# A change to a kernel

A Trainium2 kernel in raw Bass. Each change is traced through the code before it is run; then its result is given, and at the end why.

## The inputs

From the reference program:

~~~python
D_MODEL = 1024
BATCH = 1
SEQ = 512
DEPTH = 1
DEC_BATCH = 8
DEC_SEQ = 4
PAST_LEN = 2048
PAGE_SIZE = 128
H_A = 8
NOPE_DIM = 64
ROPE_DIM = 32
V_DIM = 64
Q_LORA = 768
KV_LORA = 256
MLA_THETA = 10000.0
H_B = 8
HD_B = 64
ROT_B = HD_B // 4
ROPE_THETA = 500000.0
DILATIONS = ((128, 1), (512, 4), (2048, 16))
WIN_MAX = 2048
BAND_BLOCK = 128
Q_BLOCK = 128
D_FF = -(-8 * D_MODEL // (3 * 256)) * 256
PLE_DIM = 256
EPS = 1e-6
NEG_INF = -1e30
B_WIDTH = H_B * HD_B
_A_END = Q_LORA + KV_LORA + ROPE_DIM
SPLIT_POINTS = (Q_LORA, Q_LORA + KV_LORA, _A_END, _A_END + B_WIDTH, _A_END + 2 * B_WIDTH)
IN_WIDTH = _A_END + 3 * B_WIDTH
MIX_WIDTH = H_A * V_DIM + H_B * HD_B
kernel_name = 'hybrid_mla_dilated_swa_decoder_step'
_drawn_inputs = setup_inputs
def setup_inputs(seed: int = 0) -> dict:
    key = jax.random.key(seed)
    keys = list(jax.random.split(key, 40))
    f32 = jnp.float32
    def nrm(shape, scale=1.0):
        return jax.random.normal(keys.pop(), shape, f32) * scale
    def gain(n):
        return 1.0 + 0.05 * jax.random.normal(keys.pop(), (DEPTH, n), f32)
    def dense(i, o):
        return nrm((DEPTH, i, o), i ** -0.5)
    n_pages = PAST_LEN // PAGE_SIZE
    n_used = DEC_BATCH * n_pages
    n_pool = n_used + max(1, n_used // 4)
    win_buf = min(WIN_MAX, PAST_LEN)
    page_table = jax.random.permutation(keys.pop(), n_pool)[:n_used].reshape(DEC_BATCH, n_pages).astype(jnp.int32)
    return {
        'x_prompt': nrm((BATCH, SEQ, D_MODEL)),
        'x_sample': nrm((DEC_BATCH, DEC_SEQ, D_MODEL)),
        'cache_latent': nrm((DEPTH, n_pool, PAGE_SIZE, KV_LORA)),
        'cache_krope': nrm((DEPTH, n_pool, PAGE_SIZE, ROPE_DIM)),
        'cache_swa_k': nrm((DEPTH, DEC_BATCH, win_buf, H_B, HD_B)),
        'cache_swa_v': nrm((DEPTH, DEC_BATCH, win_buf, H_B, HD_B)),
        'page_table': page_table,
        'p_prompt': nrm((DEPTH, BATCH, SEQ, PLE_DIM)),
        'p_sample': nrm((DEPTH, DEC_BATCH, DEC_SEQ, PLE_DIM)),
        'g_attn': gain(D_MODEL),
        'w_in': dense(D_MODEL, IN_WIDTH),
        'g_qa': gain(Q_LORA),
        'w_qb': dense(Q_LORA, H_A * (NOPE_DIM + ROPE_DIM)),
        'g_kva': gain(KV_LORA),
        'w_kvb': dense(KV_LORA, H_A * (NOPE_DIM + V_DIM)),
        'g_qn': gain(NOPE_DIM),
        'g_qr': gain(ROPE_DIM),
        'g_kn': gain(NOPE_DIM),
        'g_kr': gain(ROPE_DIM),
        'g_qs': gain(HD_B),
        'g_ks': gain(HD_B),
        'g_oa': gain(H_A * V_DIM),
        'g_ob': gain(B_WIDTH),
        'w_o': dense(MIX_WIDTH, D_MODEL),
        'g_ffn': gain(D_MODEL),
        'w_gate': dense(D_MODEL, D_FF),
        'w_up': dense(D_MODEL, D_FF),
        'w_down': dense(D_FF, D_MODEL),
        'g_ple': gain(D_MODEL),
        'w_ple_gate': dense(D_MODEL, D_MODEL),
        'b_ple_gate': nrm((DEPTH, D_MODEL), 0.02),
        'w_ple_proj': dense(PLE_DIM, D_MODEL),
    }
def setup_inputs(seed=0):
    import zlib
    import numpy as np
    out = dict(_drawn_inputs(seed))
    spreads = {}
    factors = {'g_qr': 5.034, 'g_kn': 2.971, 'g_ple': 8.0, 'b_ple_gate': 52.78}
    for name, (base, spread) in spreads.items():
        noise = np.random.default_rng([zlib.crc32(name.encode()), seed]).standard_normal(out[name].shape)
        drawn = base * np.exp(spread * noise) if base else spread * noise
        out[name] = __import__('jax').numpy.asarray(drawn.astype(out[name].dtype))
    for name, factor in factors.items():
        out[name] = (out[name] * factor).astype(out[name].dtype)
    return out
~~~

## The kernel

This version passes the check below. Parts that the changes do not touch are left out, as marked.

~~~python
from contextlib import ExitStack
import concourse.bass as bass
from concourse import mybir
F32 = mybir.dt.float32
F32R = mybir.dt.float32r
I32 = mybir.dt.int32
ACT = mybir.ActivationFunctionType
ALU = mybir.AluOpType
AX = mybir.AxisListType
MAX_ALL = bass.bass_isa.ReduceOp.max
P = 128
D = 1024
KD = D // P
NP_ = 512
NB, NQ = 8, 4
NS = NB * NQ
T = NP_ + NS
HT = T // 2
H = 8
NOPE, ROPE, HQ = 64, 32, 96
QL, KVL = 768, 256
KQ, KC = QL // P, KVL // P
DFF = 2816
KF = DFF // P
HD = 64
HP = H // 2
# ... lines 27 to 29 left out
EPS = 1e-6
NEG = -1e30
SC_A = HQ ** -0.5
SC_B = HD ** -0.5
NIN = 21
NU = 17
U_LAT, U_KR, U_QS, U_KS, U_VS, U_SP = 6, 8, 9, 13, 17, 23
# ... lines 37 to 50 left out
C_ONE, C_RS, C_RQ, C_ID, C_Z = (i * P for i in range(5))
C_MA = 5 * P
# ... lines 53 to 58 left out
C_MN = C_SQ + T
C_MX = C_MN + NB * 32
C_W, W_ROW = C_MN, 32
C_MW = C_MN + H * P
# ... lines 63 to 71 stand in the diff
W_DN = W_GU + 2 * HALVES[0]
W_GU2 = W_DN + KD
W_DN2 = W_GU2 + 2 * HALVES[1]
W_PL = W_DN2 + KD
def build(nc, x, cst, gains, win, wqb, wk, wv, wkt, wo, wgu, wdn, wdn2, wpl, plt, pgt, pgl, ck, cv, pt,
          y, o_lat, o_kr, o_ks, o_vs, o_ck, o_cv):
    with ExitStack() as ctx:
# ... lines 79 to 86 left out
        def sb(name, shape, dt=F32):
            n = 1
            for x in shape[1:]:
                n *= x
            return at(name, shape, room(n), dt)
        def sem(name):
            return ctx.enter_context(nc.semaphore(name))
        hT = sb("hT", [P, KD, T])
# ... lines 95 to 102 left out
        QN, QR = aT[:, 0:HP, :], uT[:, U_SP:U_SP + 2, :]
# ... lines 104 to 115 left out
        KN = kv2[:, 0:2048].rearrange("p (t n) -> p t n", n=512)
        vB = kv2[:, 2048:4096].rearrange("p (t n) -> p t n", n=512)
# ... lines 118 to 120 left out
        vNew = sb("vNew", [P, 512])
# ... lines 122 to 126 left out
        C = sb("C", [P, NC_])
        G = sb("G", [P, NG])
# ... lines 129 to 131 left out
        R = sb("R", [P, 2, T])
        tmp = sb("tmp", [P, 2, T])
# ... lines 134 to 142 left out
        ET = big[:, RING * PGW:RING * PGW + S_ALL].rearrange("p (t c) -> p t c", c=32)
        tf = tmp[:, :, :].rearrange("p a n -> p (a n)")
        qaAll = tf[:, 0:512].rearrange("p (b c) -> p b c", b=NB)
# ... lines 146 to 152 stand in the diff
        sNew = sb("sNew", [NS, 2, NB * 32])
        mNew = sb("mNew", [P, 2, NB])
        mr, m2, nm, den, rec = (sb(n, [P, 2]) for n in ("rowmax", "rowmax2", "negmax", "den", "recip"))
        mX = sb("mX", [P, 2, 4])
        warm = sb("warm", [P, 1])
        st = sb("st", [P, 3, 4, 2])
        ptab = sb("ptab", [1, NB * NPG], I32)
        ps = [ctx.enter_context(nc.psum_tensor(f"ps{i}", [P, 2, 512], F32)) for i in range(4)]
        s_x = [sem(f"x_in{k}") for k in range(KD // 2)]
        s_c, s_c2, s_g, s_wk, s_wkt, s_plt, s_pt = (sem(n) for n in (
            "const_in", "tables_in", "gains_in", "wkv_in", "wkt_in", "plt_in", "ptab_in"))
        w_in_ = [sem(f"w_in{i}") for i in range(2)]
        w_hi, w_lo = sem("w_hi"), sem("w_lo")
        n_tmp, n_hi, n_lo = sem("norm_tmp"), sem("norm_hi"), sem("norm_lo")
        h_tmp, h_hi, h_lo, pl_hi, pl_lo = (sem(n) for n in ("hid_tmp", "hid_hi", "hid_lo", "plt_hi", "plt_lo"))
        cq_hi, cq_lo = sem("cq_hi"), sem("cq_lo")
        wk_hi, wk_lo, p_hi, p_lo = (sem(n) for n in ("wk_hi", "wk_lo", "page_hi", "page_lo"))
        w_used = sem("unit_done")
        n_acc, n_clr = sem("squares_added"), sem("squares_cleared")
        n_rc, n_bc = sem("norm_reciprocal"), sem("norm_spread")
        n_sq, n_squ, n_rt, n_out, n_rot, n_nc, n_rope = (sem(n) for n in (
            "norm_sq", "norm_summed", "norm_root", "norm_out", "rot_mm", "rope_cos", "rope_out"))
        vs_mm, vs_ev, in_ev, qb_ev, k_mm, k_ev, v_mm, v_ev = (sem(n) for n in (
            "vs_mm", "vs_ev", "in_ev", "qb_ev", "k_mm", "k_ev", "v_mm", "v_ev"))
        tn_mm, tn_ev, kn_sq, kn_ss = (sem(n) for n in ("latnew_mm", "latnew_ev", "knew_sq", "knew_ssq"))
        n_rr, kn_q, kn_s = sem("rot_read"), sem("keys_sq"), sem("keys_summed")
        p_nr = sem("new_scores_read")
        a_s, a_sm, a_e, a_p, a_t, a_tc, a_pv, a_o, a_nm = (sem(n) for n in (
            "att_scores", "att_max", "att_exp", "att_recip_spread", "att_turned", "att_turned_sb", "att_pv", "att_out",
            "att_negmax"))
        dve = sem("dve_chain")
        p_read = sem("prep_read")
        p_qg, p_ab, p_all = (sem(n) for n in ("prep_qg", "prep_absorb_mm", "prep_all"))
        q_ab, p_new, p_nw, z_new, k_raw, k_sq, k_ss, k_rt = (sem(n) for n in (
            "queries_laid", "new_scores_mm", "new_scores", "new_rows_cleared", "kraw_mm", "kraw_sq", "kraw_ssq", "key_root"))
        m_sc, w_sc, m_sub, w_max, m_x, m_mx, m_nm, m_e, m_et = (sem(n) for n in (
            "mla_scores", "win_scores", "mla_scores_read", "win_scores_read", "rowmax_masked", "max_mm", "max_read",
            "exp", "exp_turned"))
        w_pv, m_pv, m_dn, m_rc, m_on, m_tt, w_o, m_o = (sem(n) for n in (
            "win_pv", "mla_pv", "den_mm", "den_recip", "out_scaled", "out_turned", "win_out", "mla_out"))
# ... lines 193 to 198 stand in the diff
        out_c, out_s, out_y = sem("copies_out"), sem("states_out"), sem("y_out")
        def cm(off, rows=slice(0, P), n=P):
            return C[rows, off:off + n]
        FULL, MID = slice(0, P), slice(NOPE, HQ)
        groups = []
        def group(tiles, gain, n=None, z=None, w=T, rope=None, split=None, acc=False, nr=2, wcol=None, late=False):
            groups.append(dict(src=tiles, dst=tiles, rows=FULL, n=n, gain=gain, z=z, w=w, rope=rope, split=split, acc=acc,
                               nr=nr, wcol=wcol, late=late))
            return len(groups) - 1
# ... lines 208 to 214 stand in the diff
        g_ks = [group([uT[:, U_KS + i, :]], G_KS, z=Z_64, rope=rope_b, wcol=C_W + (HP + i) * P) for i in range(HP)]
        g_cq = group([None] * KQ, None, z=Z_CQ, nr=0)
        g_qr = [group([QR[:, i, :]], G_QR, z=Z_32, rope=rope_a, nr=4, wcol=C_X + i * P) for i in range(2)]
        g_qn = [group([QN[:, i, :]], G_QN, z=Z_64, wcol=C_W + (HP + i) * P) for i in range(HP)]
        g_oa = group([aT[:, k, :] for k in range(HP)], G_OA, H * HD, split=(oHi, oLo))
        g_ob = group([aT[:, HP + k, :] for k in range(HP)], G_OB, H * HD, split=(oHi[:, HP:KD, :], oLo[:, HP:KD, :]))
        g_f = group([hT[:, k, :] for k in range(KD)], G_FFN, D, split=a_split, acc=True, late=True)
        g_p = group([hT[:, k, :] for k in range(KD)], G_PLE, D, split=a_split, acc=True, late=True)
        g_kn = [group([KN[:, i, :]], G_KN, z=Z_64, w=NP_, wcol=C_W + i * P) for i in range(HP)]
# ... lines 224 to 242 stand in the diff
            return ps[3 - g_qn.index(g) % 2] if g in g_qn else ps[2] if g == g_qr[1] else ps[3]
        def rot_pair(g):
            return ps[g_qr.index(g)] if g in g_qr else ps[3]
        def row_of(g):
            p, t = pack_of[g]
            return sum(groups[x]["nr"] for x in packs[p][:t])
        def sum_rows(p):
            if groups[packs[p][0]]["z"] is None:
                return FULL
            base = NOPE if p == P_KH else W_ROW
            return slice(base, base + sum(groups[g]["nr"] for g in packs[p]))
# ... lines 254 to 261 stand in the diff
        def norm_squares(g):
            for j in range(len(groups[g]["src"])):
                norm_square(g, j)
        def acc_square(g, j, m=0):
            if isinstance(m, int) and m + j < 2:
                nc.scalar.wait_ge(n_squ, sums_before[g])
            else:
                nc.scalar.wait_ge(n_acc, m + (accs_before[g] + j - 1))
            src = hT[:, bass.ds(m + j, 1), :].rearrange("p t n -> p (t n)")
            nc.scalar.activation(sq[:, j % 2, :], src, ACT.Square).then_inc(n_sq, 1)
        def acc_clear(g):
            nc.vector.memset(R[:, 1 - pack_of[g][0] % 2, :], 0.0).then_inc(n_clr, 1)
        def dve_accumulate(g, j, m=0):
            acc = R[:, 1 - pack_of[g][0] % 2, :]
            nc.vector.wait_ge(n_clr, [x for x in range(len(groups)) if groups[x]["acc"]].index(g) + 1)
            nc.vector.wait_ge(n_acc, m + (accs_before[g] + j))
            nc.vector.wait_ge(n_sq, m + (tiles_before[g] + j + 1))
# ... lines 279 to 284 stand in the diff
            nc.vector.wait_ge(n_hi, splits_before[g] + j + 1)
            nc.vector.scalar_tensor_tensor(out=aLo[:, j, :], in0=hT[:, j, :], scalar=G[:, gc:gc + 1], in1=aHi[:, j, :].bitcast(F32),
                                           op0=ALU.mult, op1=ALU.subtract).then_inc(n_lo, 1)
        def norm_root(p):
            g, w, rows = packs[p][-1], groups[packs[p][-1]]["w"], sum_rows(p)
            if p == P_KH:
                nc.scalar.wait_ge(kn_s, HP)
            else:
                nc.scalar.wait_ge(n_squ, sums_before[g + 1])
# ... lines 294 to 300 stand in the diff
        def act_hi(g):
# ... lines 302 to 308 stand in the diff
        def act_norm_split(p, between=None):
            if not groups[packs[p][0]]["acc"]:
                norm_squares(packs[p][0])
            norm_root(p)
            if between:
                between()
            act_hi(packs[p][0])
# ... lines 316 to 319 left out
            nc.vector.tensor_tensor(q["split"][1][:, j, :], tmp[:, k % 2, :], q["split"][0][:, j, :].bitcast(F32),
                                    ALU.subtract).then_inc(n_lo, 1)
        def act_weight(u, width, i=0):
            nc.scalar.wait_ge(w_in_[u % 2], i * 8 + 16 * (u // 2 + 1))
            if u >= 2:
                nc.scalar.wait_ge(w_used, i + (u - 1))
            nc.scalar.activation(wHi[:, u % 2, 0:width], ring[:, u % 2, 0:width], ACT.Copy).then_inc(w_hi, 1)
        def dve_weight(u, width, i=0):
            nc.vector.wait_ge(w_hi, i + (u + 1))
            nc.vector.tensor_tensor(wLo[:, u % 2, 0:width], ring[:, u % 2, 0:width], wHi[:, u % 2, 0:width].bitcast(F32),
                                    ALU.subtract).then_inc(w_lo, 1)
        def sum_ones(g):
            q, p = groups[g], pack_of[g][0]
            out = sum_rows(p)
            if q["z"] is None:
                return C[:, C_ONE:C_ONE + P]
            start = q["z"] + (15 - row_of(g) if q["nr"] else 0)
            return C[:, start:start + out.stop - out.start]
# ... lines 338 to 344 stand in the diff
                last = nc.tensor.matmul(ps[2][out, a, 0:hw], sum_ones(g), sq[:, k % 2, a * hw:(a + 1) * hw],
                                        start=(j == 0 and t == 0), stop=(j == len(q["src"]) - 1 and g == packs[p][-1]),
                                        skip_group_check=True)
            last.then_inc(n_squ, 1)
        def pe_norm(g):
            q, p = groups[g], pack_of[g][0]
            if q["acc"]:
                hw, out = q["w"] // 2, sum_rows(p)
                nc.tensor.wait_ge(n_rt, sums_free[p])
                nc.tensor.wait_ge(n_acc, accs_before[g + 1])
                for a in range(2):
                    last = nc.tensor.matmul(ps[2][out, a, 0:hw], sum_ones(g), R[:, 1 - p % 2, a * hw:(a + 1) * hw],
                                            start=True, stop=True)
                last.then_inc(n_squ, 1)
                return
            for j in range(len(q["src"])):
                pe_sum(g, j)
        def pe_spread(g):
            q, p = groups[g], pack_of[g][0]
            hw, src = q["w"] // 2, sum_rows(p)
            nc.tensor.wait_ge(n_rc, rt_no[p])
# ... lines 366 to 369 left out
        def pe_rot(g):
            q = groups[g]
            nc.tensor.wait_ge(n_out, out_no[g])
# ... lines 373 to 376 left out
        def pool_cos(g):
            q = groups[g]
            nc.gpsimd.wait_ge(n_out, out_no[g])
            if rope_no[g] > 1:
                nc.gpsimd.wait_ge(n_rope, rope_no[g] - 1)
            nc.gpsimd.tensor_tensor(tmp[:, 0, :], q["dst"][0], C[:, q["rope"][1]:q["rope"][1] + T],
                                    ALU.mult).then_inc(n_nc, 1)
# ... lines 384 to 388 left out
        def dve_recip(p):
            rows, w = sum_rows(p), groups[packs[p][-1]]["w"]
            nc.vector.wait_ge(n_rt, rt_no[p])
            nc.vector.reciprocal(R[rows, p % 2, 0:w], R[rows, p % 2, 0:w]).then_inc(n_rc, 1)
        def dve_scale(g, between=None):
            q, p = groups[g], pack_of[g][0]
            rows, w = q["rows"], q["w"]
            halves = lambda x: x.rearrange("p (a n) -> p a n", a=2)
            if q["z"] is None:
                nc.vector.wait_ge(n_rc, rt_no[p])
            else:
                nc.vector.wait_ge(n_bc, spread_no[g])
            for j, (src, dst) in enumerate(zip(q["src"], q["dst"])):
                gc = q["gain"] + (j if len(q["src"]) > 1 else 0)
                if q["split"]:
                    k = splits_before[g] + j
                    if k >= 2:
                        nc.vector.wait_ge(n_lo, k - 1)
                    nc.vector.scalar_tensor_tensor(out=tmp[:, k % 2, :], in0=src, scalar=G[rows, gc:gc + 1], in1=R[rows, p % 2, 0:w],
                                                   op0=ALU.mult, op1=ALU.mult).then_inc(n_tmp, 1)
                    if between and j in between:
                        between[j]()
                    if j >= 1:
                        dve_lo(g, j - 1)
                    continue
                last = nc.vector.scalar_tensor_tensor(out=halves(dst), in0=halves(src), scalar=G[rows, gc:gc + 1], in1=spread_pair(g)[rows, :, 0:w // 2],
                                                      op0=ALU.mult, op1=ALU.mult)
            if q["split"]:
                dve_lo(g, len(q["src"]) - 1)
                nc.vector.wait_ge(n_lo, splits_before[g + 1])
                nc.vector.sem_inc(n_out, 1)
            else:
                last.then_inc(n_out, 1)
        def dve_rope(g):
# ... lines 423 to 426 left out
            nc.vector.tensor_tensor(tmp[:, 1, :].rearrange("p (a n) -> p a n", a=2), rot_pair(g)[:, :, 0:HT],
                                    C[:, q["rope"][2]:q["rope"][2] + T].rearrange("p (a n) -> p a n", a=2),
                                    ALU.mult).then_inc(n_rr, 1)
            nc.vector.wait_ge(n_rr, i)
            nc.vector.wait_ge(n_nc, i)
            nc.vector.tensor_tensor(q["dst"][0], tmp[:, 0, :], tmp[:, 1, :], ALU.add).then_inc(n_rope, 1)
        def dve_norm_split(p, between=None):
            dve_recip(p)
            dve_scale(packs[p][0], between)
# ... lines 436 to 450 left out
        def sp_weight(u, src, i=0):
            if u >= 2:
                nc.sync.wait_ge(w_lo, i + (u - 1))
            nc.sync.dma_start(ring[:, u % 2, 0:src.shape[-1]], src).then_inc(w_in_[u % 2], 16)
# ... lines 455 to 472 left out
        W_WIDE, QB_WIDE, PL_WIDE = KD * P, KQ * P, (KD + 2) * P
        DN_WIDE = tuple(n * P for n in HALVES)
# ... lines 475 to 487 stand in the diff
            sp.dma_start(ptab[:, :], pt).then_inc(s_pt, 16)
            for u in range(2, NIN):
                sp_weight(W_IN + u, win[u])
            for u in range(NQT):
                sp_weight(W_QB + u, wqb[u])
# ... lines 493 to 499 left out
            def load_pages(b, ts):
                for t in ts:
                    s = (b * NPG + t) % RING
                    sp.dma_start(pgT[:, s, :], pgt[page_number(b, t), :, :].rearrange("a p n -> p (a n)")).then_inc(pg_in[s], 16)
            def load_latent(b):
                for t in range(NPG):
                    sp.dma_start(pgL[:, t, :], pgl[page_number(b, t, True), :, :].rearrange("a p n -> p (a n)")).then_inc(pl_in, 16)
            def load_win_k(b):
                sp.dma_start(cK, ck[b, :, :, PAST - W_TAIL:PAST].rearrange("c p n -> p c n")).then_inc(ck_in, 16)
            def load_win_v(b):
                sp.dma_start(cV[:, 3:NTW, :], cv[b, PAST - REC:PAST, :].rearrange("(j p) n -> p j n", p=P)).then_inc(cv_in, 16)
                for u in range(3):
                    old = cv[b, u * P * 4:(u + 1) * P * 4, :].rearrange("(g r) n -> g r n", r=16)
                    sp.dma_start(cV[:, u, :], old[:, 0:4, :]).then_inc(cv_in, 16)
            sp.wait_ge(s_pt, 16)
            sp.wait_ge(w_used, W_QB + NQT)
            load_pages(0, range(11))
            sp.wait_ge(a_pv, 2 * H)
            sp.wait_ge(out_s, 80)
            sp.dma_start(wkT, wkt).then_inc(s_wkt, 16)
            sp.wait_ge(p_new, 1)
            load_latent(0)
            sp.wait_ge(a_pv, 4 * H)
            load_win_k(0)
            sp.wait_ge(a_o, H)
            sp.wait_ge(out_s, 80)
            sp.wait_ge(p_nw, 1)
# ... lines 527 to 529 left out
            for b in range(1, NB):
                sp.wait_ge(m_sc, b)
                load_pages(b, range(RING - NPG, NPG))
                sp.wait_ge(w_sc, b)
# ... lines 534 to 536 left out
                sp.wait_ge(m_pv, b)
                load_latent(b)
                sp.wait_ge(w_pv, b)
# ... lines 540 to 542 left out
            sp.wait_ge(w_pv, NB)
            sp.dma_start(plT, plt).then_inc(s_plt, 16)
# ... lines 545 to 549 left out
            for m in range(KD):
                sp.wait_ge(pl_ev[m % 2], m // 2 + 1)
                sp.dma_start(y[m], hT[:, m, :]).then_inc(out_y, 16)
            sp.wait_ge(out_y, 16 * KD)
        @block.gpsimd
        def _(pool):
# ... lines 556 to 560 left out
            def copy_v(b, z):
                pool.dma_start(o_cv[b, z * HALF:(z + 1) * HALF, :],
                               cv[b, NQ + z * HALF:NQ + (z + 1) * HALF, :]).then_inc(out_c, 16)
# ... lines 564 to 569 stand in the diff
                if k == 3:
                    pool.wait_ge(s_c2, 16)
                    pool_cos(g_kr)
            for g in g_qs + g_ks + g_qr:
                pool_cos(g)
            pool.wait_ge(n_rope, rope_no[g_ks[-1]])
# ... lines 576 to 578 left out
            pool.wait_ge(vs_ev, 5)
            pool.dma_start(o_vs.rearrange("(t p) n -> p t n", p=P), vB).then_inc(out_s, 16)
            pool.dma_start(o_cv[:, PAST - NQ:PAST, :].rearrange("b q n -> b (q n)"),
                           vNew[0:NS, :]).then_inc(out_s, 16)
# ... lines 583 to 588 left out
                    pool.wait_ge(w_used, W_GU + 14 * (b - 4) + 3 * k + 1)
                    (copy_v if k % 2 else copy_k)(b, k // 2)
            pool.wait_ge(out_c, 16 * 4 * NB)
# ... lines 592 to 599 stand in the diff
                act.wait_ge(k_ev, n + 1)
                if n >= 2:
                    act.wait_ge(kn_s, n - 1)
                act.activation(QR[:, n % 2, 0:NP_], KN[:, n, :], ACT.Square).then_inc(kn_q, 1)
# ... lines 604 to 617 stand in the diff
            in_tile_of = [u for d in sorted(in_dst) for u in in_dst[d]]
            in_square = {D_KR: (g_kr, 0), D_LAT: (g_lat, 0), D_LAT + 1: (g_lat, 1)}
            in_square.update({D_QS + i: (g, 0) for i, g in enumerate(g_qs + g_ks)})
            act.wait_ge(z_new, 2)
            for d in range(D_CQ):
                act.wait_ge(w_used, W_IN + d + 1)
                act.activation(uT[:, in_tile_of[d], :].rearrange("p (a n) -> p a n", a=2), ps[d % 2][:, :, 0:HT],
                               ACT.Copy).then_inc(in_ev, 1)
# ... lines 626 to 631 left out
            for d in range(D_CQ, NIN):
                j = d - D_CQ
                k = sums_before[g_cq] + j
                act.wait_ge(w_used, W_IN + d + 1)
                act.wait_ge(n_squ, k - 1)
                act.activation(sq[:, k % 2, :].rearrange("p (a n) -> p a n", a=2), ps[d % 2][:, :, 0:HT], ACT.Square).then_inc(n_sq, 1)
                act.activation(cqHi[:, j, :].rearrange("p (a n) -> p a n", a=2), ps[d % 2][:, :, 0:HT], ACT.Copy,
                               scale=G[:, G_QA + j:G_QA + j + 1]).then_inc(cq_hi, 1)
# ... lines 640 to 642 left out
            for h in range(NQT):
                act.wait_ge(w_used, W_QB + h + 1)
                act.activation((QR[:, h, :] if h < 2 else QN[:, h - 2, :]).rearrange("p (a n) -> p a n", a=2),
                               ps[(NIN + h) % 2][:, :, 0:HT], ACT.Copy).then_inc(qb_ev, 1)
# ... lines 647 to 650 left out
            for t in range(2):
                act.wait_ge(v_mm, t + 1)
                act.activation(vA[:, t, :], ps[1][:, t, :], ACT.Copy).then_inc(v_ev, 1)
            norm_root(P_QH)
            for t in range(2, 4):
                act.wait_ge(v_mm, t + 1)
                act.activation(vA[:, t, :], ps[0][:, t - 2, :], ACT.Copy).then_inc(v_ev, 1)
            act.wait_ge(v_mm, 5)
            act.wait_ge(n_rope, rope_no[g_ks[-1]])
            act.activation(tmp[0:NS, 1, 0:512], ps[3][0:NS, 0, :], ACT.Square).then_inc(kn_sq, 1)
            act.wait_ge(tn_mm, 1)
            act.activation(latNew[0:NS, :], ps[3][0:NS, 1, 0:KVL], ACT.Copy).then_inc(tn_ev, 1)
            act.wait_ge(kn_ss, 1)
            act.activation(rkN[:, :], rkN[:, :], ACT.Sqrt, scale=1.0 / NOPE, bias=G[0:NS, G_EPS:G_EPS + 1]).then_inc(k_rt, 1)
# ... lines 665 to 696 left out
            def key_root(b):
                act.wait_ge(k_ss, (b + 1) * NPG)
                act.activation(ssq[:, b % 2, :], ssq[:, b % 2, :], ACT.Sqrt, scale=1.0 / NOPE,
                               bias=G[:, G_EPS:G_EPS + 1]).then_inc(k_rt, 1)
# ... lines 701 to 705 left out
            def scaled(b):
# ... lines 707 to 746 left out
            def act_ffn(w0, wd, tiles, width, before, after):
                def gate_up(f, j, nxt):
# ... lines 749 to 754 left out
                    act.activation(dst, sq[:, j, :], ACT.Copy).then_inc(h_hi, 1)
# ... lines 756 to 788 left out
            act.activation(plHi[:, :, :], plT, ACT.Copy).then_inc(pl_hi, 1)
            act_weight(W_PL + 1, PL_WIDE)
            norm_root(P_P)
            def act_ple(m, j, more):
                act.wait_ge(pl_rs, m + (j + 1))
                act.activation(tmp[:, j, :], tmp[:, j, :], ACT.Sigmoid, bias=G[:, bass.ds(m + (B_PLE + j), 1)]).then_inc(pl_act, 1)
# ... lines 795 to 798 left out
                    act_ple(m, j, True)
            for j in range(2):
                act_ple(KD - 2, j, False)
# ... lines 802 to 809 stand in the diff
                if d - 2 >= D_CQ:
                    pe.wait_ge(cq_lo, d - 1 - D_CQ)
                mm3(W_IN + d, P, ps[d % 2], FULL, a_split, step=1 if d == 0 else 0, mid=pe_mid.get(d)).then_inc(w_used, 1)
            def query(h):
# ... lines 814 to 818 left out
                mm3(W_QB + h, P, ps[d % 2], FULL, (cqHi, cqLo), nk=KQ, step=0 if h else 1, parts=cq_lo,
                    mid=pe_mid.get(d)).then_inc(w_used, 1)
            def vs_turn(t):
# ... lines 822 to 825 left out
                else:
                    pe.wait_ge(vs_ev, t - 1)
# ... lines 828 to 830 left out
            def keys(n):
                if n < 2:
                    pe.wait_ge(vs_ev, n + 4)
                    pe.wait_ge(n_out, out_no[g_lat])
# ... lines 835 to 837 left out
                for k in range(KC):
                    last = mm(ps[3][:, (n + 1) % 2, :], wK[:, k, n * P:(n + 1) * P], uT[:, U_LAT + k, 0:NP_],
                              start=(k == 0), stop=(k == KC - 1))
                last.then_inc(k_mm, 1)
# ... lines 842 to 849 stand in the diff
                              stop=(n == HP - 1), skip_group_check=True)
                last.then_inc(kn_s, 1)
            def key_spread(n):
                pe.wait_ge(k_ev, HP)
                pe.wait_ge(n_out, out_no[g_kn[n]] - 1)
                pe_spread(g_kn[n])
            heads_b = g_qs + g_ks
            def b_spread(i):
                if i == 0:
                    pe.wait_ge(n_out, out_no[g_kn[-1]])
                elif i == 1:
                    pe.wait_ge(n_out, out_no[heads_b[0]])
# ... lines 862 to 864 left out
            def b_rot(i):
                if i + 1 < len(heads_b):
                    pe.wait_ge(n_out, out_no[heads_b[i + 1]])
                else:
                    pe.wait_ge(n_rr, rope_no[heads_b[i - 1]])
                pe_rot(heads_b[i])
            def kr_spread():
                pe.wait_ge(s_c2, 16)
                pe_spread(g_kr)
            def lat_spread():
                pe.wait_ge(n_out, out_no[g_kr])
                pe_spread(g_lat)
            def kr_rot():
                pe.wait_ge(n_out, out_no[g_lat])
                pe_rot(g_kr)
            def each(*steps):
                def run():
                    for f, *x in steps:
                        f(*x)
# ... lines 884 to 897 stand in the diff
                            24: each((pe_sum, g_qn[0])), 25: each((pe_sum, g_qn[1]))})
            for d in range(NIN + NQT):
                in_tile(d) if d < NIN else query(d - NIN)
                if d in pe_post:
                    pe_post[d]()
            def values_of(t):
                n = P if t < 4 else NS
                out = ps[1][:, t, :] if t < 2 else ps[0][:, t - 2, :] if t < 4 else ps[3][0:NS, 0, :]
                for k in range(KC):
                    last = mm(out, uT[:, U_LAT + k, t * P:t * P + n], (wV if t < 4 else wK)[:, k, :],
                              start=(k == 0), stop=(k == KC - 1))
                last.then_inc(v_mm, 1)
            pe_sum(g_qn[2])
# ... lines 911 to 916 stand in the diff
            values_of(3)
            pe.wait_ge(n_rr, rope_no[g_ks[-1]])
            values_of(4)
            for k in range(KC):
                last = pe.transpose(ps[3][0:NS, 1, k * P:(k + 1) * P], uT[:, U_LAT + k, NP_:T], cm(C_ID))
# ... lines 922 to 931 left out
            pe.wait_ge(n_out, out_no[g_qn[0]])
            pe_spread(g_qn[2])
            pe.wait_ge(n_out, out_no[g_qn[1]])
            pe_spread(g_qn[3])
            pe.wait_ge(n_rope, len(turning))
            pe.wait_ge(n_out, out_no[g_qn[3]])
# ... lines 938 to 1109 left out
            for m in range(KD):
                if m >= 2:
                    pe.wait_ge(wo_ev, m - 1)
                mm3(W_O + m, P, ps[m % 2], FULL, o_split, step=0 if m else splits_before[g_oa] + 1).then_inc(w_used, 1)
            def pe_ffn(w0, wd, tiles, before):
                def gate_up(f, j, step=0):
                    pe.wait_ge(gu_ev[j], f + before // 2)
                    for z in range(2):
                        if before and j == 0:
                            pe.wait_ge(dn_ev[z], KD // 2)
                        mm3(w0 + 2 * j + z, P, ps[2 * j + z], FULL, a_split, i=f * 4, step=0 if z else step).then_inc(w_used, 1)
                        if step and not z:
                            pe_norm(g_f)
                if not before:
                    gate_up(0, 0, splits_before[g_f] + 1)
                    pe.wait_ge(n_rt, rt_no[P_F])
# ... lines 1126 to 1148 left out
            pe.wait_ge(n_rt, rt_no[P_P])
            ple(0, 1)
            with pe.Fori(1, KD // 2) as m:
                for j in range(2):
                    ple(m, j)
        @block.vector
# ... lines 1155 to 1165 stand in the diff
                v.wait_ge(cq_hi, j + 1)
                v.scalar_tensor_tensor(out=cqLo[:, j, :].rearrange("p (a n) -> p a n", a=2), in0=ps[(D_CQ + j) % 2][:, :, 0:HT],
                                       scalar=G[:, G_QA + j:G_QA + j + 1],
                                       in1=cqHi[:, j, :].rearrange("p (a n) -> p a n", a=2).bitcast(F32),
                                       op0=ALU.mult, op1=ALU.subtract).then_inc(cq_lo, 1)
            heads_b = g_qs + g_ks
# ... lines 1172 to 1178 stand in the diff
                if d == 7:
                    v.wait_ge(s_c2, 16)
                if d in dve_mid:
# ... lines 1182 to 1192 left out
            v.tensor_reduce(rkN[:, :], tmp[0:NS, 1, 0:512].rearrange("p (h d) -> p h d", h=H), AX.X, ALU.add).then_inc(kn_ss, 1)
# ... lines 1194 to 1417 left out
            def ple(m, j, more):
                v.wait_ge(n_rc, rt_no[P_P])
                v.wait_ge(w_used, m + (W_PL + j + 1))
                v.tensor_tensor(tmp[:, j, :].rearrange("p (a n) -> p a n", a=2), ps[2 * j][:, :, 0:HT],
                                R[:, P_P % 2, :].rearrange("p (a n) -> p a n", a=2), ALU.mult).then_inc(pl_rs, 1)
# ... lines 1423 to 1425 left out
                v.tensor_tensor(o2, ps[2 * j + 1][:, :, 0:HT], t2, ALU.mult).then_inc(pl_mul, 1)
# ... lines 1427 to 1430 left out
                v.tensor_tensor(h2, o2, h2, ALU.add).then_inc(pl_ev[j], 1)
# ... lines 1432 to 1436 left out
def constants():
    import numpy as np
    c = np.zeros((P, NC_), np.float32)
    i = np.arange(P)
    c[:, C_ONE:C_ONE + P] = 1
    c[:64, Z_64 + 15] = c[64:, Z_64 + 16] = 1 / HD
# ... lines 1443 to 1448 stand in the diff
    c[W_ROW:W_ROW + 8, C_X:C_X + 2 * P] = np.arange(8)[:, None] == np.arange(2 * P)[None] // 32
    c[:, C_ID:C_ID + P] = np.eye(P)
# ... lines 1451 to 1479 left out
    for b in range(NB):
        same = (np.arange(NS)[:, None] // NQ == b)
        dist = q[None] - np.arange(NS)[:, None] % NQ
        c[:NS, C_MN + b * 32:C_MN + (b + 1) * 32] = np.tile(np.where(same & (dist >= 0), 0, NEG), (1, H))
        c[:NS, C_MX + b * 32:C_MX + (b + 1) * 32] = np.tile(np.where(same, multiplicity(dist) * SC_B, NEG), (1, H))
    return c
def kernel(**inputs):
# ... lines 1487 to 1505 left out
    gains = np.zeros((P, NG), np.float32)
    for name, col in (("g_attn", G_ATT), ("g_ffn", G_FFN), ("g_ple", G_PLE), ("b_ple_gate", B_PLE), ("g_qa", G_QA),
                      ("g_kva", G_KVA), ("g_oa", G_OA), ("g_ob", G_OB)):
        g = a[name][0].reshape(-1, P).T
        gains[:, col:col + g.shape[1]] = g
    for name, col in (("g_qn", G_QN), ("g_kn", G_KN), ("g_qr", G_QR), ("g_kr", G_KR)):
# ... lines 1512 to 1518 stand in the diff
    order = np.concatenate([old[4:].ravel(), old[:4].T.ravel(), np.arange(PAST - REC, PAST)])
    tok = lambda p, s: np.concatenate([p.reshape(NP_, -1), s.reshape(NS, -1)])
    arr = dict(
        x=feat(tok(a["x_prompt"], a["x_sample"])),
        cst=constants(),
        gains=gains,
        win=np.stack([tiles(w_in[:, c], P) for c in in_cols]),
# ... lines 1526 to 1558 left out
    sp, ss = rows(o["o_ks"].transpose(1, 0, 2), 512)
# ... lines 1560 to 1566 left out
~~~

## The check

Each version is built for the chip and then run in the instruction-level simulator with its race detector on. The run must end, and the outputs must be finite and agree with the reference within bounds. A version can fail by a data race, a semaphore race, a deadlock, NaN or inf, wrong values, a read of memory that it has not written, or a refusal by the build. The simulator fills memory that was never written with NaN and refuses most reads of bytes that still belong to an earlier tile.

## Change 1, to the kernel above

~~~diff
--- before.py
+++ after.py
@@ -63,9 +63,11 @@
 C_DH = C_MW + NTW * 32
 C_M8 = C_DH + P
 C_X = C_M8 + 8
-NC_ = C_X + 2 * P
-G_ATT, G_FFN, G_PLE, B_PLE, G_QA, G_KVA, G_QN, G_KN, G_QS, G_KS, G_OA, G_OB, G_EPS, G_QR, G_KR, G_EPS2, NG = (
-    0, 8, 16, 24, 32, 38, 40, 41, 42, 43, 44, 48, 52, 53, 54, 55, 56)
+C_E1 = C_X + 2 * P
+C_E2 = C_E1 + 16
+NC_ = C_E2 + 16
+G_ATT, G_FFN, G_PLE, B_PLE, G_QA, G_KVA, G_QN, G_KN, G_QS, G_KS, G_OA, G_OB, G_EPS, G_QR, G_KR, G_EPS2, G_EPS3, NG = (
+    0, 8, 16, 24, 32, 38, 40, 41, 42, 43, 44, 48, 52, 53, 54, 55, 56, 57)
 W_IN, W_QB = 0, NIN
 W_O = W_QB + NQT
 W_GU = W_O + KD
@@ -146,7 +148,9 @@
         dg = tf[:, 512:1024].rearrange("p (a z n) -> p a z n", a=2, z=2)
         oAbs = tf[:, 512:1024].rearrange("p (c h n) -> p c h n", c=KC, h=H)
         S, E, RK = C[:, C_CS:C_CS + S_ALL], C[:, C_CS + S_ALL:C_CS + 2 * S_ALL], C[:, C_CS + 2 * S_ALL:C_CS + 2 * S_ALL + 512]
-        qg = sb("qg", [P, HP, NS])
+        qg = E[:, 0:HP * NS].rearrange("p (c n) -> p c n", c=HP)
+        xs = sb("xs", [P, T])
+        rT = sb("rT", [P, 5])
         ssq = sb("ssq", [P, 2, P])
         rkN = sb("rkN", [NS, H])
         tN = C[0:NS, C_CS + 2 * S_ALL:C_CS + 2 * S_ALL + 512].rearrange("p (a n) -> p a n", a=2)
@@ -193,6 +197,7 @@
         pg_in = [sem(f"page_in{i}") for i in range(RING)]
         pl_in, ck_in, cv_in = sem("pages_in"), sem("ck_in"), sem("cv_in")
         oa_mm, oa_ev = sem("oa_mm"), sem("oa_ev")
+        x_sq, x_acc, x_mm, x_rt, x_rc = (sem(n) for n in ("x_squares", "x_added", "x_mean", "x_root", "x_recip"))
         wo_ev, gu_act, pl_act, pl_mul = (sem(n) for n in ("wo_ev", "silu", "ple_gate", "ple_gated"))
         g_rs, u_rs, pl_rs = (sem(n) for n in ("gate_scaled", "up_scaled", "ple_scaled"))
         gu_ev, dn_ev, pl_ev = ([sem(f"{n}{j}") for j in range(2)] for n in ("gateup_ev", "down_ev", "ple_ev"))
@@ -208,7 +213,7 @@
         a_split = (aHi, aLo)
         o_split = (oHi, oLo)
         rope_a, rope_b = (C_RQ, C_CQ, C_SQ), (C_RS, C_CS, C_SS)
-        g_x = group([hT[:, k, :] for k in range(KD)], G_ATT, D, split=a_split)
+        g_x = group([hT[:, k, :] for k in range(KD)], G_ATT, D, split=a_split, late=True)
         g_kr = group([uT[:, U_KR, :]], G_KR, z=Z_32, rope=rope_a, nr=4, wcol=C_X)
         g_lat = group([uT[:, U_LAT + k, :] for k in range(KC)], G_KVA, z=Z_LAT, wcol=C_W + 2 * P)
         g_qs = [group([uT[:, U_QS + i, :]], G_QS, z=Z_64, rope=rope_b, wcol=C_W + i * P) for i in range(HP)]
@@ -224,19 +229,19 @@
         packs = [[g_x], [g_kr, g_lat], g_qs + g_ks, [g_cq] + g_qr + g_qn, g_kn, [g_oa], [g_ob], [g_f], [g_p]]
         P_X, P_IN, P_S, P_QH, P_KH, P_OA, P_OB, P_F, P_P = range(len(packs))
         pack_of = {g: (p, t) for p, gs in enumerate(packs) for t, g in enumerate(gs)}
-        roots = [P_X, P_IN, P_KH, P_S, P_QH, P_OA, P_OB, P_F, P_P]
+        roots = [P_IN, P_KH, P_S, P_QH, P_OA, P_OB, P_F, P_P]
         rt_no = {p: i + 1 for i, p in enumerate(roots)}
-        sums_free = {P_X: 0, P_IN: rt_no[P_X], P_KH: rt_no[P_X], P_S: rt_no[P_IN], P_QH: rt_no[P_S], P_OA: rt_no[P_QH],
+        sums_free = {P_IN: 0, P_KH: 0, P_S: rt_no[P_IN], P_QH: rt_no[P_S], P_OA: rt_no[P_QH],
                      P_OB: rt_no[P_OA], P_F: rt_no[P_OB], P_P: rt_no[P_F]}
-        scaled = [g_x, g_kr, g_lat] + g_kn + g_qs + g_ks + g_qr + g_qn + [g_oa, g_ob, g_f, g_p]
+        scaled = [g_kr, g_lat] + g_kn + g_qs + g_ks + g_qr + g_qn + [g_oa, g_ob, g_f, g_p]
         out_no = {g: i + 1 for i, g in enumerate(scaled)}
-        root_free = {P_S: out_no[g_x], P_KH: out_no[g_x], P_QH: out_no[g_lat], P_OA: out_no[g_qn[-1]], P_OB: out_no[g_ks[-1]],
+        root_free = {P_QH: out_no[g_lat], P_OA: out_no[g_qn[-1]], P_OB: out_no[g_ks[-1]],
                      P_F: out_no[g_oa], P_P: out_no[g_ob]}
         spread_no = {g: i + 1 for i, g in enumerate(g for g in scaled if groups[g]["z"] is not None)}
         turning = [g_kr] + g_qs + g_ks + g_qr
         rope_no = {g: i + 1 for i, g in enumerate(turning)}
-        tiles_before = [sum(len(g["src"]) for g in groups[:i]) for i in range(len(groups) + 1)]
-        sums_before = [sum(1 if g["acc"] else len(g["src"]) for g in groups[:i]) for i in range(len(groups) + 1)]
+        tiles_before = [sum(len(g["src"]) for g in groups[1:i]) for i in range(len(groups) + 1)]
+        sums_before = [sum(1 if g["acc"] else len(g["src"]) for g in groups[1:i]) for i in range(len(groups) + 1)]
         accs_before = [sum(len(g["src"]) for g in groups[:i] if g["acc"]) for i in range(len(groups) + 1)]
         splits_before = [sum(len(g["src"]) for g in groups[:i] if g["split"]) for i in range(len(groups) + 1)]
         def spread_pair(g):
@@ -254,8 +259,6 @@
         def norm_square(g, j=0):
             q = groups[g]
             k = sums_before[g] + j
-            if g == g_x and j % 2 == 0:
-                nc.scalar.wait_ge(s_x[j // 2], 16)
             if k >= 2:
                 nc.scalar.wait_ge(n_squ, k - 1)
             nc.scalar.activation(sq[:, k % 2, 0:q["w"]], q["src"][j], ACT.Square).then_inc(n_sq, 1)
@@ -279,6 +282,8 @@
             nc.vector.tensor_tensor(acc, sq[:, j % 2, :], acc, ALU.add).then_inc(n_acc, 1)
         def raw_hi(g, j):
             gc = groups[g]["gain"] + j
+            if g == g_x:
+                nc.scalar.wait_ge(s_x[j // 2], 16)
             nc.scalar.activation(aHi[:, j, :], hT[:, j, :], ACT.Copy, scale=G[:, gc:gc + 1]).then_inc(n_hi, 1)
         def raw_lo(g, j):
             gc = groups[g]["gain"] + j
@@ -294,7 +299,7 @@
             if p in root_free:
                 nc.scalar.wait_ge(n_out, root_free[p])
             scale = 1.0 / groups[g]["n"] if groups[g]["n"] else 1.0
-            eps = G_EPS2 if p == P_QH else G_EPS
+            eps = {P_IN: G_EPS2, P_S: G_EPS2, P_QH: G_EPS3}.get(p, G_EPS)
             nc.scalar.activation(R[rows, p % 2, 0:w].rearrange("p (a n) -> p a n", a=2),
                                  ps[2][rows, :, 0:w // 2], ACT.Sqrt, scale=scale,
                                  bias=G[rows, eps:eps + 1]).then_inc(n_rt, 1)
@@ -302,7 +307,7 @@
             q = groups[g]
             for j in range(len(q["src"])):
                 k = splits_before[g] + j
-                nc.scalar.wait_ge(n_tmp, k + 1)
+                nc.scalar.wait_ge(n_tmp, k + 1 - KD)
                 nc.scalar.activation(q["split"][0][:, j, :], tmp[:, k % 2, :], ACT.Copy).then_inc(n_hi, 1)
         def sqrt_table():
             nc.scalar.activation(warm[:, :], G[:, G_EPS:G_EPS + 1], ACT.Sqrt)
@@ -338,7 +343,7 @@
         def pe_sum(g, j=0):
             q, (p, t) = groups[g], pack_of[g]
             hw, out, k = q["w"] // 2, sum_rows(p), tiles_before[g] + j
-            if t == 0 and j == 0 and p != P_X:
+            if t == 0 and j == 0 and sums_free[p]:
                 nc.tensor.wait_ge(n_rt, sums_free[p])
             nc.tensor.wait_ge(n_sq, k + 1)
             for a in range(2):
@@ -475,13 +480,13 @@
         block = ctx.enter_context(nc.Block())
         @block.sync
         def _(sp):
+            sp.dma_start(G[:, :], gains).then_inc(s_g, 16)
             sp.dma_start(hT[:, 0:2, :], x[:, 0:2, :]).then_inc(s_x[0], 16)
-            sp.dma_start(G[:, :], gains).then_inc(s_g, 16)
-            sp.dma_start(C[:, 0:C_MA], cst[:, 0:C_MA]).then_inc(s_c, 16)
+            sp_weight(W_IN, win[0])
             for k in range(1, KD // 2):
                 sp.dma_start(hT[:, 2 * k:2 * k + 2, :], x[:, 2 * k:2 * k + 2, :]).then_inc(s_x[k], 16)
-            for u in range(2):
-                sp_weight(W_IN + u, win[u])
+            sp_weight(W_IN + 1, win[1])
+            sp.dma_start(C[:, 0:C_MA], cst[:, 0:C_MA]).then_inc(s_c, 16)
             sp.dma_start(C[:, C_MA:], cst[:, C_MA:]).then_inc(s_c2, 16)
             sp.dma_start(wK[:, :, :], wk).then_inc(s_wk, 16)
             sp.dma_start(wV[:, :, :], wv).then_inc(s_wk, 16)
@@ -564,6 +569,16 @@
             pool.memset(vNew[:, :], 0.0).then_inc(z_new, 1)
             pool.memset(latNew[:, :], 0.0).then_inc(z_new, 1)
             pool.wait_ge(z_new, 2)
+            pool.wait_ge(s_x[0], 16)
+            pool.tensor_tensor(xs[:, :], hT[:, 0, :], hT[:, 0, :], ALU.mult).then_inc(x_acc, 1)
+            for k in range(1, KD):
+                pool.wait_ge(s_x[k // 2], 16)
+                if k >= 3:
+                    pool.wait_ge(x_acc, k - 1)
+                pool.tensor_tensor(tmp[:, k % 2, :], hT[:, k, :], hT[:, k, :], ALU.mult).then_inc(x_sq, 1)
+                pool.wait_ge(x_sq, k)
+                pool.wait_ge(x_acc, k)
+                pool.tensor_tensor(xs[:, :], xs[:, :], tmp[:, k % 2, :], ALU.add).then_inc(x_acc, 1)
             for k in range(8):
                 pool.wait_ge(w_used, 2 * k + 1)
                 copy_k(k // 2, k % 2)
@@ -592,8 +607,11 @@
         @block.scalar
         def _(act):
             act.wait_ge(s_g, 16)
-            act.wait_ge(s_c, 16)
-            act_norm_split(P_X, lambda: (act_weight(0, W_WIDE), act_weight(1, W_WIDE)))
+            for j in range(KD):
+                raw_hi(g_x, j)
+                if j == 1:
+                    act_weight(0, W_WIDE)
+            act_weight(1, W_WIDE)
             def key_copy(n):
                 act.wait_ge(k_mm, n + 1)
                 act.activation(KN[:, n, :], ps[3][:, (n + 1) % 2, :], ACT.Copy).then_inc(k_ev, 1)
@@ -604,14 +622,21 @@
             def vs_copy(t):
                 act.wait_ge(vs_mm, t + 1)
                 n = P if t < 4 else NS
-                act.activation(vB[:, t, :] if t < 4 else vNew[0:NS, :], ps[3][0:n, t % 2, :], ACT.Copy).then_inc(vs_ev, 1)
+                act.wait_ge(x_rc, 1)
+                act.activation(vB[:, t, :] if t < 4 else vNew[0:NS, :], ps[3][0:n, t % 2, :], ACT.Copy,
+                               scale=rT[0:n, t:t + 1]).then_inc(vs_ev, 1)
+            def x_root():
+                act.wait_ge(x_mm, 1)
+                act.activation(rT[:, 0:4], ps[3][:, 0, 496:500], ACT.Sqrt, scale=1.0 / D, bias=G[:, G_EPS:G_EPS + 1])
+                act.activation(rT[0:NS, 4:5], ps[3][0:NS, 0, 500:501], ACT.Sqrt, scale=1.0 / D,
+                               bias=G[0:NS, G_EPS:G_EPS + 1]).then_inc(x_rt, 1)
             def two_keys(n):
                 key_copy(n)
                 key_copy(n + 1)
             def two_vs(t):
                 vs_copy(t)
                 vs_copy(t + 1)
-            act_post = {3: lambda: norm_root(P_IN), 7: lambda: two_vs(0), 8: lambda: two_vs(2), 9: lambda: vs_copy(4),
+            act_post = {3: lambda: norm_root(P_IN), 4: x_root, 7: lambda: two_vs(0), 8: lambda: two_vs(2), 9: lambda: vs_copy(4),
                         10: lambda: two_keys(0), 11: lambda: two_keys(2), 12: lambda: norm_root(P_KH), D_CQ: lambda: norm_root(P_S)}
             in_dst = {D_KR: [U_KR], D_LAT: [U_LAT, U_LAT + 1], D_VS: [U_VS + i for i in range(HP)],
                       D_QS: [U_QS + i for i in range(HP)], D_KS: [U_KS + i for i in range(HP)]}
@@ -802,8 +827,20 @@
         @block.tensor
         def _(pe):
             mm = nc.tensor.matmul
-            pe.wait_ge(s_c, 16)
-            pe_norm(g_x)
+            def x_sum(p):
+                out = sum_rows(p)
+                start = C_E2 if p == P_QH else C_E1
+                pe.wait_ge(s_c2, 16)
+                pe.wait_ge(x_acc, KD)
+                for a in range(2):
+                    mm(ps[2][out, a, 0:HT], C[:, start:start + out.stop - out.start], xs[:, a * HT:(a + 1) * HT],
+                       start=False, stop=False, skip_group_check=True)
+            def x_mean():
+                pe.wait_ge(x_acc, KD)
+                for t in range(5):
+                    n = P if t < 4 else NS
+                    last = mm(ps[3][0:n, 0, 496 + t:497 + t], xs[:, t * P:t * P + n], C[:, C_ONE:C_ONE + 1], start=True, stop=True)
+                last.then_inc(x_mm, 1)
             def in_tile(d):
                 if d >= 2:
                     pe.wait_ge(in_ev, min(d - 1, D_CQ))
@@ -842,8 +879,6 @@
             def key_sum(n):
                 g = g_kn[n]
                 out, hw = sum_rows(P_KH), NP_ // 2
-                if n == 0:
-                    pe.wait_ge(n_rt, sums_free[P_KH])
                 pe.wait_ge(kn_q, n + 1)
                 for a in range(2):
                     last = mm(ps[2][out, a, 0:hw], sum_ones(g), QR[:, n % 2, a * hw:(a + 1) * hw], start=(n == 0),
@@ -884,14 +919,14 @@
                 return run
             pe_mid = {7: kr_rot, 14: each((key_spread, 1)), 15: each((key_spread, 3)), 17: each((b_spread, 0))}
             pe_mid.update({18 + i: each((b_rot, i)) for i in range(8)})
-            pe_post = {1: each((pe_sum, g_kr)), 2: each((pe_sum, g_lat, 0)), 3: each((pe_sum, g_lat, 1)), 5: kr_spread, 6: lat_spread,
+            pe_post = {1: each((pe.wait_ge, s_c, 16), (pe_sum, g_kr)), 2: each((pe_sum, g_lat, 0)), 3: each((x_sum, P_IN), (pe_sum, g_lat, 1)), 4: x_mean, 5: kr_spread, 6: lat_spread,
                        7: each((vs_turn, 0), (vs_turn, 1)),
                        8: each((pe_sum, g_qs[0]), (vs_turn, 2), (vs_turn, 3)), 9: each((pe_sum, g_qs[1]), (vs_turn, 4)),
                        10: each((pe_sum, g_qs[2]), (keys, 0), (keys, 1)),
                        11: each((pe_sum, g_qs[3]), (key_sum, 0), (key_sum, 1), (keys, 2), (keys, 3)),
                        12: each((pe_sum, g_ks[0]), (key_sum, 2), (key_sum, 3)),
                        13: each((pe_sum, g_ks[1]), (key_spread, 0)), 14: each((pe_sum, g_ks[2]), (key_spread, 2)),
-                       15: each((pe_sum, g_ks[3]))}
+                       15: each((x_sum, P_S), (pe_sum, g_ks[3]))}
             pe_post.update({16: each((pe_sum, g_cq, 0))})
             pe_post.update({17 + i: each((pe_sum, g_cq, 1 + i), (b_spread, 1 + i)) for i in range(5)})
             pe_post.update({22: each((pe_sum, g_qr[0]), (b_spread, 6)), 23: each((pe_sum, g_qr[1]), (b_spread, 7)),
@@ -911,6 +946,7 @@
             pe.wait_ge(qb_ev, NQT - 1)
             values_of(0)
             values_of(1)
+            x_sum(P_QH)
             pe_sum(g_qn[3])
             pe.wait_ge(qb_ev, NQT)
             values_of(2)
@@ -1155,11 +1191,17 @@
         def _(v):
             for used in (h_tmp, pl_mul):
                 v.sem_inc(used, FIRST)
-            for k in range(KD // 2):
-                v.wait_ge(s_x[k], 16)
             v.wait_ge(s_g, 16)
-            v.wait_ge(s_c, 16)
-            dve_norm_split(P_X, {1: lambda: dve_weight(0, W_WIDE), 4: lambda: dve_weight(1, W_WIDE)})
+            for j in range(KD):
+                v.wait_ge(s_x[j // 2], 16)
+                raw_lo(g_x, j)
+                if j == 1:
+                    dve_weight(0, W_WIDE)
+            dve_weight(1, W_WIDE)
+            def x_recip():
+                v.wait_ge(x_rt, 1)
+                v.reciprocal(rT[:, 0:4], rT[:, 0:4])
+                v.reciprocal(rT[0:NS, 4:5], rT[0:NS, 4:5]).then_inc(x_rc, 1)
             def key_scale(n):
                 dve_scale(g_kn[n])
             def cq_rest(j):
@@ -1172,7 +1214,7 @@
             dve_mid = {7: lambda: dve_rope(g_kr), 14: lambda: key_scale(1), 15: lambda: key_scale(3),
                        17: lambda: dve_scale(heads_b[0])}
             dve_mid.update({18 + i: (lambda i=i: dve_rope(heads_b[i])) for i in range(8)})
-            dve_post = {3: lambda: dve_recip(P_IN), 5: lambda: dve_scale(g_kr), 6: lambda: dve_scale(g_lat),
+            dve_post = {3: lambda: dve_recip(P_IN), 4: x_recip, 5: lambda: dve_scale(g_kr), 6: lambda: dve_scale(g_lat),
                         12: lambda: dve_recip(P_KH), 13: lambda: key_scale(0), 14: lambda: key_scale(2), 15: lambda: dve_recip(P_S)}
             dve_post.update({17 + i: (lambda i=i: dve_scale(heads_b[1 + i])) for i in range(7)})
             for d in range(NIN + NQT):
@@ -1443,6 +1485,8 @@
     for j in range(4):
         c[32 * j:32 * j + 32, Z_32 + 15 + j] = 1 / ROPE
     c[:, Z_CQ:Z_CQ + 32] = EPS / QL
+    c[:, C_E1:C_E1 + 16] = EPS / D
+    c[:, C_E2:C_E2 + 16] = EPS * EPS / D
     c[:, Z_LAT + 15:Z_LAT + 17] = 1 / KVL
     c[W_ROW:W_ROW + 16, C_W:C_W + H * P] = np.arange(16)[:, None] == np.arange(H * P)[None] // 64
     c[NOPE:NOPE + 8, C_W:C_W + HP * P] = np.arange(8)[:, None] == np.arange(HP * P)[None] // 64
@@ -1512,7 +1556,7 @@
         gains[:, col] = np.tile(a[name][0], P // a[name].shape[-1])
     for name, col in (("g_qs", G_QS), ("g_ks", G_KS)):
         gains[:HD, col] = gains[HD:, col] = a[name][0]
-    gains[:, G_EPS], gains[:, G_EPS2] = EPS, EPS * EPS
+    gains[:, G_EPS], gains[:, G_EPS2], gains[:, G_EPS3] = EPS, EPS * EPS, EPS * EPS * EPS
     lat = a["cache_latent"][0]
     ck = a["cache_swa_k"][0].reshape(NB, PAST, HP, P)
     old = np.arange(PAST - REC).reshape(STR, 16).T
~~~

### Trace

**Step 1. Hunks in order.**
- Constants: `C_E1`, `C_E2` (16 columns each) follow `C_X`; `G_EPS3` is column 56.
- `qg` becomes a view of `E`; new `xs` [P,544] and `rT` [P,5].
- New semaphores `x_sq, x_acc, x_mm, x_rt, x_rc`.
- `g_x` gets `late=True` and leaves `scaled`, `roots`, and the tile and sum counts.
- `norm_square` loses its `s_x` wait and `raw_hi` gains one. `norm_root` picks another epsilon; `act_hi` waits `k + 1 - KD`. `pe_sum` waits for `n_rt` only when `sums_free[p]` is nonzero.
- SP loads gains, x, weight 0, more x, weight 1, then the tables.
- Pool sums squares into `xs` through `tmp`.
- ACT and DVE make the raw split. `x_root` and `x_recip` make `rT`, which scales `vs_copy`.
- PE gets `x_sum` (`ps[2]`) and `x_mean` (`ps[3]`, bank 0, columns 496..500). `key_sum` loses a wait.
- Host tables gain EPS/D, EPS²/D and EPS³.

**Step 2. Is the arithmetic equivalent?** With u = r·u' and r⁻² = mean(x²)+EPS, the epsilon term for u' is EPS·mean(x²)+EPS². `C_E1` = EPS/D with bias `G_EPS2` gives that for P_IN and P_S. For P_QH the term is EPS·mean(cq'²)+EPS²·mean(x²)+EPS³. Existing `Z_CQ`, new `C_E2` and `G_EPS3` give it. P_KH normalises keys made from the already scaled latent, so `G_EPS` holds. The SWA values have no norm, and `scale=rT[0:n, t:t + 1]` restores r per token on transposed rows. The values agree.

**Step 3. Widths of `x_sum`.** P_IN has 4+2 = 6 rows, P_S 8·2 = 16, P_QH 0+2·4+4·2 = 16. Each fits 16 columns, from partition 32. Each `x_sum` stands after its pack's first `start=True` matmul and before the last one: post 3 before `g_lat,1`, post 15 before `g_ks[3]`, and before `g_qn[3]`. The final `n_squ` increment is therefore behind it in PE order, and matmuls complete in order. `C_E1` is loaded under `s_c2`, which `x_sum` waits for.

**Step 4. Counts.** `tiles_before[g_kr]` = 0, and P_IN's root waits `n_squ` ≥ 3, met by one kr and two latent sums. P_S ends at 11. `raw_hi` brings `n_hi` to 8, and `raw_lo` brings `n_lo` to 8. At `g_oa`, k = 8 and `n_tmp` ≥ 1, the first increment that semaphore now receives. `dve_scale` there waits `n_lo` ≥ 7, already met. These agree.

**Step 5. Pool loop.** First, `xs` = x0² gives `x_acc` 1. k=1 writes `tmp[1]`, waits `x_sq` 1 and `x_acc` 1, and adds, giving 2. k=3 reuses `tmp[1]` after `x_acc` ≥ 2, so the k=1 add is done. k=7 waits `x_acc` ≥ 6 before writing, then adds at 7 to reach 8 = KD. Does DVE's later `tmp[:, 1]` write in `dve_rope(g_kr)` race? It follows `dve_scale(g_kr)`, whose root needs P_IN's sums and thus `x_acc` ≥ 8. That closes it. All operands are SBUF, legal for Pool.

**Step 6. Startup and removed waits.** ACT waits gains and each `s_x`; DVE waits both as well. `act_weight(0)` needs only weight 0's DMA, which SP issues without a wait. PE reads C first at post 1, behind `s_c`; `x_mean` is later. `R[0]` has no earlier user of the same rows now that P_X is gone, so dropping the P_S and P_KH root waits leaves no old reader. In `key_sum`, `ps[2]` rows 64..71 are another quadrant than P_IN's rows 32..37. No cycle appears among the added waits.

**Step 7. `rT`.** `x_root` writes columns 0:4, then column 4 for 32 rows, with the increment on the second. ACT is strict FIFO. DVE's two reciprocals wait `x_rt`, and `x_rc` is on the last. `vs_copy` waits `x_rc`. Partitions 32..127 of column 4 are never read. This is sound.

**Step 8. `ps[3]` bank 0.** `x_mean` at PE post 4 writes columns 496..500, and `x_root` at ACT post 4 reads them. Next, `kr_spread` at PE post 5 writes through `spread_pair(g_kr)` = `ps[3]`, columns 0:272 of both banks. Does anything make it wait for `x_root`?
- `in_tile(5)` waits `in_ev` ≥ 4, that is copies 0..3. ACT's copy 4 and `x_root` come later.
- Weight 5 may be converted once `w_used` ≥ 4, before iteration 4's gate; its exact place is left out.
- `kr_spread` waits `s_c2`, and `pe_spread` waits `n_rc` ≥ 1. That comes from `dve_recip(P_IN)` at DVE post 3, before `x_recip` at post 4.
- Nothing on PE waits `x_rt` or `x_rc`.

Even `in_tile(6)`, with `in_ev` ≥ 5, would prove only copy 4. The rest of `pe_spread` (366 to 369) is left out, so the printed lines show no order.

**Step 9. Do separate columns save it?** The bytes are disjoint: 0:272 against 496:501. The Trainium skill's PSUM page says a TensorE write and a ScalarE read of one bank and quadrant collide whatever the columns. `x_root` reads all four quadrants of bank 0. If ACT is held in iteration 4, for instance by a weight copy, PE can finish tile 5 and reach the spread while the Sqrt reads. Tile 5 is long, so actual overlap need not occur on every schedule. DVE's own reads are safe: `dve_scale(g_kr)` follows `x_recip` on DVE.

**Step 10. `qg` in `E`.** Its 128 columns were loaded by the `s_c2` DMA and may carry rope tables. The writers of `qg` and the first exponentials are left out, so this stays undecided and carries no verdict. Growth is 2176+20+128+4−512 bytes before any rounding, under 2 KiB, and no total can be formed.

**Step 11. Weighing.** The algebra, counts and Pool accumulation hold. The one fault found is PE's `kr_spread` write against ACT's `x_root` read in `ps[3]` bank 0, unordered by any printed wait. A check by bank would report it; a check by bytes would let it pass, because the columns differ. The forecast is an unordered PSUM bank access, with real room for a pass.

Verdict before the run: it fails with a data race (chance of passing: 46 in 100).

### Result

The version failed with a data race.

~~~text
PsumBankConflict: PSUM bank conflict (core 0): PE WRITE(ps3) and the earlier Activation READ(ps3) both use PSUM bank 6, partitions 0-31, and nothing orders them: the earlier instruction is Activation instruction #26 and engine PE is only synchronized with Activation instructions through #22.
Prior Instruction I-3093 : ACT Activation out=[dt.float32@rT_84_set+4:[[5, 32], [1, 1]]] in=[dt.float32@ps3_set+500:[[1024, 32], [1, 1]], dt.float32@G_70_set+52:[[57, 32], [1, 1]], 0.0009765625, 0] func=ActivationFunctionType.Sqrt  update:S[x_root]++1
Current Instruction I-5088 :  PE Matmult wait:S[norm_reciprocal]>=1 out=[dt.float32@ps3_set:[[1024, 128], [1, 272]]] in=[dt.float32@R_74_set+35360:[[1088, 6], [1, 272]], dt.float32@C_69_set+181608:[[5512, 6], [1, 128]]] start_tensor_calc=True stop_tensor_calc=True tile_size=(32, 128) tile_position=(32, 0) 
~~~

## Trying a fix

Steps 8 and 9 found it: Activation #26, the second Sqrt of `x_root`, reads bank 6 at ps3 column 500; the PE Matmult writing 272 columns is `kr_spread`'s, ordered only through #22. PE needs a wait on `x_rt` before that write.

~~~diff
--- before.py
+++ after.py
@@ -906,4 +906,5 @@
             def kr_spread():
                 pe.wait_ge(s_c2, 16)
+                pe.wait_ge(x_rt, 1)
                 pe_spread(g_kr)
             def lat_spread():
~~~

The increment of `x_rt` sits on the second Sqrt, so both reads of ps3 precede the spread. ACT's post 4 needs only tile 4 and `x_mean`, both before `kr_spread` on PE, so no cycle is likely. The count never passes 1. The main risk is a fault hidden so far: `qg` now lies in `E`, over columns of the constant tables, and its writers and readers are left out. Chance of passing: 77 in 100.

The patched version passed the check.

The pass confirms that the `x_rt` wait orders both `x_root` reads before the spread and closes no cycle; the patched version was not run on a chip. It also clears the `qg` doubt for this check. The patch cures the fault and gives up the overlap of `kr_spread` with `x_root`. "needs only tile 4 and `x_mean`" is too narrow: `norm_root(P_IN)`, before it on ACT, needs the sums of PE's posts 1 to 3, which also stand before `kr_spread` on PE. Lines 626 to 631 of ACT's loop are left out, so for them only the pass shows that no cycle closes. Waiting for `x_rc` would also do.

## Why change 1 failed

The rule comes from the message and the Trainium skill's PSUM page: two engines may not use one bank and quadrant unordered, even at disjoint columns.

Before the change, ACT had no read of `ps[3]` at that point, so the same `kr_spread` lines had nothing to wait for.

The skill page says an overlap on the chip raises `PSUM_COLLISION` and mostly gives wrong reads. Whether the two would overlap in time on the chip was not measured.

The trace in hindsight. Steps 8 and 9 decided the case, and both hold. Recounted: 3 and 11 sums, 6 and 16 rows, `n_tmp` ≥ 1, `n_lo` ≥ 7, and growth of 1816 bytes before any rounding. Step 8 left open the unprinted rest of `pe_spread`; the message shows that the left-out lines give PE no later order with ACT. Step 9's weight-copy delay was a guess at left-out lines. The doubt of step 10 about `qg` in `E` is settled for the simulator only, since the patched version keeps that view. The hedge of step 11 between a check by bank and one by bytes is settled: by bank.

To carry over. When a change parks a small result in spare columns of a PSUM bank, check that the next access by another engine to that bank and quadrant is ordered after the last read of that result, directly or through another semaphore; a wait that proves only an earlier instruction on the reading engine is not enough.
